# A change to a kernel

A Trainium2 kernel in raw Bass. Each change is traced through the code before it is run; then its result is given, and at the end why.

## The inputs

From the reference program:

~~~python
D_MODEL = 1024
BATCH = 1
SEQ = 1024
DEPTH = 1
DEC_BATCH = 1
DEC_SEQ = 256
PAST_LEN = 128
N_MEM = 256
EPS = 1e-6
HG_HEADS = 4
HG_DK = D_MODEL // 8
HG_DV = D_MODEL // 8
HG_WIDTH = HG_HEADS * HG_DV
HG_CHUNK = 64
DA_HEADS = 4
DA_DK = D_MODEL // 16
DA_DV = 2 * DA_DK
DA_WIDTH = DA_HEADS * DA_DV
Q_BLOCK = 128
MIX_WIDTH = HG_WIDTH + DA_WIDTH
IN_COLS = 3 * HG_HEADS * HG_DK + 2 * HG_HEADS * HG_DV + 2 * DA_HEADS * 2 * DA_DK + DA_HEADS * DA_DV
CA_HEADS = 4
CA_DH = D_MODEL // CA_HEADS
N_GROUPS = 4
EXP_PER_GROUP = 8
N_EXPERTS = N_GROUPS * EXP_PER_GROUP
TOP_K = 2
D_EXPERT = D_MODEL // 2
MOE_BLOCK = 128
kernel_name = 'hymba_hgrn2_diffattn_hmoe_encoder'
_drawn_inputs = setup_inputs
def setup_inputs(seed: int = 0) -> dict:
    key = jax.random.key(seed)
    ks = jax.random.split(key, 32)
    nrm = jax.random.normal
    f32 = jnp.float32
    def gain(k, shape):
        return 1.0 + 0.02 * nrm(k, shape, f32)
    return {
        'x_prompt': nrm(ks[0], (BATCH, SEQ, D_MODEL), f32),
        'x_sample': nrm(ks[1], (DEC_BATCH, DEC_SEQ, D_MODEL), f32),
        'mem_prompt': nrm(ks[2], (BATCH, N_MEM, D_MODEL), f32),
        'mem_sample': nrm(ks[3], (DEC_BATCH, N_MEM, D_MODEL), f32),
        'g_mix': gain(ks[4], (DEPTH, D_MODEL)),
        'w_in': nrm(ks[5], (DEPTH, D_MODEL, IN_COLS), f32) * D_MODEL ** -0.5,
        'hg_lb': 0.1 * nrm(ks[6], (DEPTH + 1, HG_HEADS * HG_DK), f32),
        'g_hg': gain(ks[7], (DEPTH, HG_HEADS * HG_DV)),
        'lam_q1': 0.1 * nrm(ks[8], (DEPTH, DA_DK), f32),
        'lam_k1': 0.1 * nrm(ks[9], (DEPTH, DA_DK), f32),
        'lam_q2': 0.1 * nrm(ks[10], (DEPTH, DA_DK), f32),
        'lam_k2': 0.1 * nrm(ks[11], (DEPTH, DA_DK), f32),
        'g_da': gain(ks[12], (DEPTH, DA_DV)),
        'w_out': nrm(ks[13], (DEPTH, MIX_WIDTH, D_MODEL), f32) * MIX_WIDTH ** -0.5,
        'g_ca': gain(ks[14], (DEPTH, D_MODEL)),
        'g_mem': gain(ks[15], (DEPTH, D_MODEL)),
        'w_cq': nrm(ks[16], (DEPTH, D_MODEL, D_MODEL), f32) * D_MODEL ** -0.5,
        'w_ckv': nrm(ks[17], (DEPTH, D_MODEL, 2 * D_MODEL), f32) * D_MODEL ** -0.5,
        'w_co': nrm(ks[18], (DEPTH, D_MODEL, D_MODEL), f32) * D_MODEL ** -0.5,
        'g_ffn': gain(ks[19], (DEPTH, D_MODEL)),
        'w_rg': nrm(ks[20], (DEPTH, D_MODEL, N_GROUPS), f32) * D_MODEL ** -0.5,
        'b_rg': 0.01 * nrm(ks[21], (DEPTH, N_GROUPS), f32),
        'w_re': nrm(ks[22], (DEPTH, D_MODEL, N_EXPERTS), f32) * D_MODEL ** -0.5,
        'b_re': 0.01 * nrm(ks[23], (DEPTH, N_EXPERTS), f32),
        'w_gate': nrm(ks[24], (DEPTH, N_EXPERTS, D_MODEL, D_EXPERT), f32) * D_MODEL ** -0.5,
        'w_up': nrm(ks[25], (DEPTH, N_EXPERTS, D_MODEL, D_EXPERT), f32) * D_MODEL ** -0.5,
        'w_down': nrm(ks[26], (DEPTH, N_EXPERTS, D_EXPERT, D_MODEL), f32) * D_EXPERT ** -0.5,
        'g_final': gain(ks[27], (D_MODEL,)),
    }
def setup_inputs(seed=0):
    import zlib
    import numpy as np
    out = dict(_drawn_inputs(seed))
    spreads = {}
    factors = {'hg_lb': 4.495,
     'g_hg': 3.741,
     'lam_k1': 5.238,
     'lam_q2': 5.681,
     'g_da': 3.013,
     'g_ca': 7.345,
     'g_mem': 6.88,
     'b_rg': 64.0,
     'b_re': 29.008,
     'g_final': 9.645,
     'g_ffn': 8.0}
    for name, (base, spread) in spreads.items():
        noise = np.random.default_rng([zlib.crc32(name.encode()), seed]).standard_normal(out[name].shape)
        drawn = base * np.exp(spread * noise) if base else spread * noise
        out[name] = __import__('jax').numpy.asarray(drawn.astype(out[name].dtype))
    for name, factor in factors.items():
        out[name] = (out[name] * factor).astype(out[name].dtype)
    return out
~~~

## The kernel

This version passes the check below. Parts that the changes do not touch are left out, as marked.

~~~python
import math
from contextlib import ExitStack
import concourse.bass as bass
from concourse import mybir
F32 = mybir.dt.float32
F32R = mybir.dt.float32r
I32 = mybir.dt.int32
U32 = mybir.dt.uint32
ALU = mybir.AluOpType
ACT = mybir.ActivationFunctionType
AX = mybir.AxisListType
ds = bass.ds
P = 128
D = 1024
KC = D // P
# ... lines 16 to 21 left out
HW = HEADS * P
# ... lines 23 to 42 left out
class Mem:
# ... lines 44 to 56 left out
    def over(self, name, address, shape, dt=F32):
        return self.nc.alloc_sbuf_tensor_at(f"{self.tag}_{name}", shape, dt, offset=address)
    def ps(self, name, shape, dt=F32):
        return self.stack.enter_context(self.nc.psum_tensor(f"{self.tag}_{name}", shape, dt))
    def sem(self, name):
        self.sems.append(self.nc.alloc_semaphore(f"{self.tag}_{name}"))
        return self.sems[-1]
# ... lines 64 to 83 left out
    at = 0
# ... lines 85 to 90 left out
        at = stop + 1
    for i in range(looped, pairs):
        pair(i, pairs_left=pairs - i)
def rows_of(sources, i, u):
    rows, tiles = sources[0]
# ... lines 96 to 103 left out
SILUS = ("q", "g")
SIGMOIDS = SILUS + GATES
CHUNKS_OF_PAIR = 5
def front(nc, tag, sources, gain, hg_lb, lam_vecs, ident, eps, lb, one_minus_lb, lb_minus_one, lam, weight, out,
          mem_sources, mem_gain, mem_split, mem_high, mem_low, at, w_out, out_split, w_next, next_split,
          first_x, first_x_in, head_start, where_i, landed):
    group_size = HW
    chunks = KC // 2
    tiles = NT // 2
    HALF = SEQ_P // 2
    HK = KC // 2
    steps = [(g, kind, j) for g, kind in enumerate(BY_TOKEN) for j in range(tiles)]
    NS = len(steps)
    first_step = [g * tiles for g in range(len(BY_TOKEN))]
    chunk_in_step = {first_step[g] + c: (g + 1) * chunks + c for g in range(len(BY_TOKEN) - 1) for c in range(chunks)}
# ... lines 119 to 127 stand in the diff
    gate_no = lambda p, c: CHUNKS_OF_PAIR * (p - first_gate) + c
    gate_chunks = CHUNKS_OF_PAIR * (sig_pairs - first_gate)
    S1, S3, S2, S4 = range(1, 5)
    with Mem(nc, tag) as m:
# ... lines 132 to 134 left out
        ss, rstd = m.sb("ss", [P, NT + mem_tiles]), m.sb("rstd", [P, NT + mem_tiles])
# ... lines 136 to 138 left out
        s_at = {S2: at + 32768, S4: at + 49152, S1: at + 81920, S3: at + 98304}
        s = {i: m.over(f"s{i}", s_at[i], [P, 2, HK, HALF], F32R) for i in s_at}
        s_raw = {i: m.over(f"s{i}_raw", s_at[i] + 4 * HK * HALF, [P, HK, HALF]) for i in s_at}
        w_low = (m.over("w_low0", at + 114688, [P, KC, group_size], F32R),
                 m.over("w_low1", at + 184320, [P, KC, group_size], F32R))
        w_high = (m.over("w_high0", at + 131072, [P, KC, group_size], F32R),
# ... lines 145 to 153 left out
        out_raw = m.over("out_raw", at + 90112, [P, 2, 2, group_size])
        out_low = m.over("out_low", at + 90112, [P, 2, 2, group_size], F32R)
        mem_tile = m.over("mem_tile", at + 98304, [P, 2, KC, P], F32R)
        out_high = m.over("out_high", at + 106496, [P, 2, 2, group_size], F32R)
        ones = m.over("ones", early, [DK, P])
        lb_rows, lb_e = (m.over(name, early + 4 * P + 32 * i, [P, 2, HEADS]) for i, name in enumerate(("lb_rows", "lb_e")))
        lb_top, lb_total, vecs, prods, lam_e = (m.over(name, early + 4 * P + 32 * (i + 2), shape) for i, (name, shape) in enumerate((
            ("lb_top", [P, HEADS]), ("lb_total", [P, HEADS]), ("vecs", [DK, 4]), ("prods", [DK, 2]), ("lam_e", [P, 2]))))
        first_pair_raw = m.over("first_pair_raw", at + 36864, [P, KC, 2 * P])
        pair_raw = m.over("pair_raw", at + 126976, [P, 2, KC, 2 * P])
        spread = m.over("spread", at + 163840, [P, 2, HK, P])
        slot = m.over("slot", at + 167936, [P, 8, 2, HK, P], F32R)
# ... lines 166 to 172 stand in the diff
        lam_ps = x_t[:, 0:2]
        bank = lambda i: acc[:, i // 3, i % 3 * HALF:(i % 3 + 1) * HALF]
        p1_ps, p2_ps, p6_ps, p5_ps, p7_ps, p3_ps, p4_ps = (bank(i) for i in (2, 5, 3, 0, 4, 1, 4))
        sample_ps = lambda p: x_t[:, p % 2 * HALF:(p % 2 + 1) * HALF]
        first_raw_in = [m.sem(f"first_raw_in{u}") for u in range(2)]
        w_in, acc_read, stored, x_in, out_in, out_stored = (
            [m.sem(f"{name}{u}") for u in range(2)] for name in ("w_in", "acc_read", "stored", "x_in", "out_in", "out_stored"))
        (out_high_done, out_low_done, next_in, next_high_done, mem_stored, mem_in, head_ones_done, ones_done, where_done,
         where_i_done, high_done, low_done, mm_done, clamp_done, sig_done, one_done) = (m.sem(name) for name in (
             "out_high_done", "out_low_done", "next_in", "next_high_done", "mem_stored", "mem_in", "head_ones_done",
             "ones_done", "where_done", "where_i_done", "high_done", "low_done", "mm_done", "clamp_done", "sig_done",
             "one_done"))
        (zero_done, ident_done, g_in, rstd_done, xn_done, turned, x_high_done, x_low_done, lb_in, lb_shifted, lb_exp_done,
# ... lines 186 to 192 stand in the diff
        (s_raw_done, s_high_done, s_ready, t_done, slot_high_done, slot_ready, slot_used, p1_ready, p1_copied, c11_done, u4_done,
         sample_ready, sample_copied, u2_done, u3_done, c22_done, c12_done, c21_done, part_clamp_done, part_sig_done,
         part_done, lf_done) = (m.sem(name) for name in (
             "s_raw_done", "s_high_done", "s_ready", "t_done", "slot_high_done", "slot_ready", "slot_used", "p1_ready",
             "p1_copied", "c11_done", "u4_done", "sample_ready", "sample_copied", "u2_done", "u3_done", "c22_done", "c12_done",
             "c21_done", "part_clamp_done", "part_sig_done", "part_done", "lf_done"))
# ... lines 199 to 213 left out
        def wait_pair_raw(eng, p):
            if p == 0:
                eng.wait_ge(first_pair_in, 16)
# ... lines 217 to 224 left out
        def out_rows(p, c, lf=False):
            kind, j = pairs[p]
# ... lines 227 to 240 left out
        with nc.Block() as block:
            @block.sync
            def _(sp):
# ... lines 244 to 261 left out
                def load_out(r):
                    if r < 2:
                        sp.wait_ge(xn_done, NT)
                        sp.wait_ge(turned, NT)
                    else:
                        sp.wait_ge(out_stored[r % 2], 32 * (r // 2))
                    sp.dma_start(out_raw[:, r % 2], w_out[r * P:(r + 1) * P, :].rearrange("p (a n) -> p a n", a=2)
                                 ).then_inc(out_in[r % 2], 16)
                def load_pair(p):
                    kind, j = pairs[p]
                    col = IN_GROUPS.index(kind) * group_size + j * 2 * P
# ... lines 273 to 276 left out
                    else:
                        sp.wait_ge(slot_ready, 8 * (p - 1))
# ... lines 279 to 291 stand in the diff
                        sp.dma_start(first_x[:, u, j].rearrange("p (h t) -> p h t", h=HEADS),
                                     rows[:, token].rearrange("(h p) t -> p h t", p=P)).then_inc(first_x_in[u], 16)
# ... lines 294 to 302 left out
                for n in range(tiles):
# ... lines 304 to 306 left out
                    if n == 1:
                        with nc.allow_non_contiguous_dma(reason="a few columns of 128 or 64 numbers"):
                            for r in range(2):
                                sp.dma_start(lb_rows[:, r], hg_lb[r].rearrange("(h p) -> p h", p=P)).then_inc(lb_in, 16)
                            for j, vec in enumerate(lam_vecs):
# ... lines 312 to 318 left out
                load_out(0)
                load_out(1)
                load_chunk(2 * chunks + 1)
                for j in range(1, mem_tiles):
# ... lines 323 to 338 stand in the diff
                    for part in range(2):
                        sp.dma_start((mem_high, mem_low)[u][:, part * HK:(part + 1) * HK].bitcast(F32),
                                     mem_split[u][:, part * HK:(part + 1) * HK]).then_inc(mem_in, 16)
                def store_last(c, done):
                    sp.wait_ge(done, last_pair + 1)
                    sp.dma_start(out_rows(last_pair, c), as_stored(chunk_of[:, c], c)).then_inc(landed, 16)
# ... lines 345 to 348 left out
            def _(act):
# ... lines 350 to 359 left out
                def round_x(t):
                    act.wait_ge(turned, t + 1)
                    act.activation(tokens_of(t, 0), by_k(x_t[:]), ACT.Copy).then_inc(x_high_done, 1)
# ... lines 363 to 371 left out
                def round_mem(j):
# ... lines 373 to 375 left out
                    act.activation(mem_tile[:, 0].rearrange("p k t -> p (k t)"), x_t[:], ACT.Copy).then_inc(x_high_done, 1)
                def round_chunk(c):
# ... lines 378 to 384 left out
                    act.activation(w_high[g % 2][:, 2 * kk:2 * kk + 2], chunk_raw(c), ACT.Copy).then_inc(high_done, 1)
                def wide_sigmoid(n):
                    act.wait_ge(clamp_done, silu_before[n] + 1)
                    act.activation(wide_sig[:], wide_sig[:], ACT.Exp, scale=-1.0)
                    act.drain()
                    act.activation(wide_sig[:], wide_sig[:], ACT.Ln, bias=one[:, 0:1])
                    act.drain()
                    act.activation(wide_sig[:], wide_sig[:], ACT.Exp, scale=-1.0).then_inc(sig_done, 1)
                def copy_out(n):
                    u = n % 2
                    act.wait_ge(mm_done, n + 1)
                    if n >= 2:
                        act.wait_ge(stored[u], 16 * (n // 2))
                    act.activation(staged[:, u, 0:2 * HW], acc[:, u, 0:2 * HW], ACT.Copy).then_inc(acc_read[u], 1)
                def round_out(r):
                    act.wait_ge(out_in[r % 2], 16 * (r // 2 + 1))
# ... lines 401 to 406 stand in the diff
                def round_slot(p, i):
                    if i == 0:
# ... lines 409 to 416 left out
                    act.activation(slot[:, i, 0], slot_source(p, i), ACT.Copy).then_inc(slot_high_done, 1)
                def round_next(p, i):
                    if p < last_pair:
                        round_slot(p + 1, i)
                def copy_p1(p):
# ... lines 422 to 424 left out
                    act.activation(partial[:, 0], p1_ps, ACT.Copy, scale=scale_of(p)).then_inc(p1_copied, 1)
                def copy_sample(p):
                    act.wait_ge(sample_ready, p + 1)
                    wait_chunk_free(act, p, 2)
                    act.activation(chunk_of[:, 2], sample_ps(p), ACT.Copy, scale=scale_of(p)).then_inc(sample_copied, 1)
                def sigmoid(p, c):
                    if not 0 <= p < sig_pairs:
                        return
                    n = chunk_no(p, c)
                    part = sig[:, n % 3]
                    act.wait_ge(part_clamp_done, n + 1)
                    act.activation(part, part, ACT.Exp, scale=-1.0)
                    act.drain()
                    act.activation(part, part, ACT.Ln, bias=one[:, 0:1])
                    act.drain()
                    act.activation(part, part, ACT.Exp, scale=-1.0).then_inc(part_sig_done, 1)
                    if pairs[p][0] in GATES:
                        g = gate_no(p, c)
                        act.drain()
                        if g == 0:
                            act.wait_ge(lb_done, 1)
                        if g >= 3:
                            act.wait_ge(lf_stored[g % 3], 16 * (g // 3))
                        for h, cols in heads_of(p, c):
                            done = act.activation(staged_lf[:, g % 3, cols], part[:, cols], ACT.Ln,
                                                  scale=one_minus_lb[:, h:h + 1], bias=lb[:, h:h + 1])
                        done.then_inc(lf_done, 1)
# ... lines 452 to 460 left out
                for n in range(tiles):
# ... lines 462 to 467 left out
                    copy_out(n)
# ... lines 469 to 476 left out
                for n, (g, kind, j) in enumerate(steps):
                    if n < tiles:
                        continue
                    if n in chunk_in_step:
                        round_chunk(chunk_in_step[n])
                    if first_mem < n <= first_mem + mem_tiles:
# ... lines 483 to 502 stand in the diff
                    copy_p1(p)
                    sigmoid(p - 1, 3)
                    sigmoid(p - 1, 4)
                    round_next(p, 0)
                    round_next(p, 1)
# ... lines 508 to 523 stand in the diff
            def _(dve):
                dve.memset(one[:], 1.0).then_inc(one_done, 1)
                dve.memset(ones[:], 1.0)
# ... lines 527 to 540 left out
                def low_mem(j):
                    dve.wait_ge(x_high_done, NT + j + 1)
                    dve.tensor_tensor(mem_tile[:, 1].rearrange("p k t -> p (k t)"), x_t[:],
                                      mem_tile[:, 0].rearrange("p k t -> p (k t)").bitcast(F32),
                                      ALU.subtract).then_inc(x_low_done, 1)
                def low_x(t):
                    dve.wait_ge(x_high_done, t + 1)
                    dve.tensor_tensor(tokens_of(t, 1), by_k(x_t[:]), tokens_of(t, 0).bitcast(F32),
                                      ALU.subtract).then_inc(x_low_done, 1)
                def subtract_chunk(c):
                    g, kk = divmod(c, chunks)
                    dve.wait_ge(high_done, c + 1)
                    dve.tensor_tensor(w_low[g % 2][:, 2 * kk:2 * kk + 2], chunk_raw(c),
                                      w_high[g % 2][:, 2 * kk:2 * kk + 2].bitcast(F32),
                                      ALU.subtract).then_inc(low_done, 1)
# ... lines 556 to 562 left out
                        dve.wait_ge(stored[u], 16 * (n // 2))
                    dve.tensor_tensor(staged[:, u, 0:2 * HW], acc[:, u, 0:2 * HW], wide_sig[:],
                                      ALU.mult).then_inc(acc_read[u], 1)
# ... lines 566 to 571 stand in the diff
                    dve.tensor_tensor(s_raw[i][:], h1, h2, sign)
                    dve.drain()
                    dve.tensor_tensor(s_raw[i][:], s_raw[i][:], l1, ALU.add)
                    dve.drain()
                    dve.tensor_tensor(s_raw[i][:], s_raw[i][:], l2, sign).then_inc(s_raw_done, 1)
                def low_s(i):
                    dve.wait_ge(s_high_done, i)
                    dve.drain()
                    dve.tensor_tensor(s[i][:, 1], s_raw[i][:], s[i][:, 0].bitcast(F32), ALU.subtract).then_inc(s_ready, 1)
                    dve.drain()
                def differences(p):
                    wait_pair_raw(dve, p)
                    dve.drain()
                    dve.tensor_tensor(spread[:, 0], weights_of(p, 0, 1), weights_of(p, 0, 0),
                                      ALU.subtract).then_inc(t_done, 1)
                    dve.drain()
                    dve.tensor_tensor(spread[:, 1], weights_of(p, 1, 1), spread[:, 0], ALU.subtract).then_inc(t_done, 1)
                    dve.drain()
                def low_slot(p, i):
                    dve.wait_ge(slot_high_done, 8 * p + i + 1)
                    dve.tensor_tensor(slot[:, i, 1], slot_source(p, i), slot[:, i, 0].bitcast(F32),
                                      ALU.subtract).then_inc(slot_ready, 1)
                def prepare(p, *which):
                    if p > last_pair:
                        return
                    for i in which:
                        if i == 1:
                            differences(p)
                        if i == 4:
                            dve.drain()
                            dve.tensor_tensor(spread[:, 1], weights_of(p, 1, 0), spread[:, 1], ALU.subtract)
                            dve.tensor_tensor(spread[:, 0], weights_of(p, 1, 1), weights_of(p, 0, 1),
                                              ALU.subtract).then_inc(t_done, 1)
                            dve.drain()
                            dve.sem_inc(t_done, 1)
                        low_slot(p, i)
# ... lines 608 to 646 left out
                def finish(p, c):
                    if not 0 <= p < sig_pairs:
                        return
                    n = chunk_no(p, c)
                    dve.wait_ge(part_sig_done, n + 1)
                    if pairs[p][0] in SILUS:
                        done = dve.tensor_tensor(chunk_of[:, c], chunk_of[:, c], sig[:, n % 3], ALU.mult)
                    else:
                        for h, cols in heads_of(p, c):
                            done = dve.tensor_scalar(chunk_of[:, c, cols], sig[:, n % 3, cols], lb_minus_one[:, h:h + 1],
                                                     one_minus_lb[:, h:h + 1], ALU.mult, ALU.add)
                    done.then_inc(part_done, 1)
# ... lines 659 to 680 left out
                dve.tensor_tensor(lb_rows[:], lb_rows[:], lb_top[:].unsqueeze(1).to_broadcast([P, 2, HEADS]),
                                  ALU.subtract).then_inc(lb_shifted, 1)
# ... lines 683 to 694 left out
                dve.tensor_tensor(lam[:], lam_e[:, 0:1], lam_e[:, 1:2], ALU.subtract)
                dve.drain()
                dve.tensor_scalar(lam[:], lam[:], LAM_INIT, None, ALU.add)
                for n, (g, kind, j) in enumerate(steps[:first_step[2]]):
                    if n < tiles:
# ... lines 700 to 702 left out
                    if first_mem < n <= first_mem + mem_tiles:
                        low_mem(n - first_mem - 1)
                    if first_mem <= n < first_mem + mem_tiles:
                        scale_mem(n - first_mem)
                    wide_silu(n)
                    for r in out_rounds.get(n, ()):
# ... lines 709 to 715 stand in the diff
                low_s(S1)
                prepare(0, 0, 1, 2, 3, 4, 5, 6, 7)
                low_s(S3)
                dve.wait_ge(where_i_done, 1)
                combine(S2, s[S1], top[:, 0], ALU.subtract)
                low_s(S2)
                dve.wait_ge(mm_done, NS - 1)
                combine(S4, top[:, 1], s[S2], ALU.subtract)
                low_s(S4)
                for p in range(len(pairs)):
                    finish(p - 1, 3)
                    prepare(p + 1, 0)
                    finish(p - 1, 4)
                    prepare(p + 1, 1)
# ... lines 730 to 750 stand in the diff
                    prepare(p + 1, 7)
            @block.tensor
            def _(pe):
# ... lines 754 to 818 left out
                for p in range(len(pairs)):
# ... lines 820 to 824 left out
                    if p < 2:
                        pe.wait_ge(x_low_done, NT + mem_tiles)
# ... lines 827 to 850 left out
                    by_column(4, p7_ps, s[S3]).then_inc(slot_used, 1)
# ... lines 852 to 864 left out
            def _(pool):
# ... lines 866 to 886 left out
                def mark_heads():
# ... lines 888 to 890 left out
                    for u, first in enumerate((0, P - 1)):
                        pool.memset(head_start[:, u].rearrange("p (h t) -> p h t", h=HEADS)[:, :, first:first + 1], 0.0)
                def store_out(r):
                    pool.wait_ge(out_low_done, r + 1)
# ... lines 895 to 900 stand in the diff
                        pool.dma_start(mem_split[part][:, :, j * P:(j + 1) * P],
                                       mem_tile[:, part].bitcast(F32)).then_inc(mem_stored, 16)
                for n, (g, kind, j) in enumerate(steps):
                    u = n % 2
                    if n == tiles:
                        find_where()
                    if first_mem < n <= first_mem + mem_tiles:
                        store_mem(n - first_mem - 1)
                    pool.wait_ge(acc_read[u], n // 2 + 1)
                    pool.dma_start(out[kind][j * 2 * P:(j + 1) * 2 * P, :].rearrange("(r p) c -> p r c", p=P),
                                   staged[:, u, 0:2 * HW].rearrange("p (r c) -> p r c", c=HW)).then_inc(stored[u], 16)
                    for r in out_rounds.get(n, ()):
                        store_out(r)
                def store_chunk(p, c):
                    kind, _ = pairs[p]
                    if kind in SIGMOIDS:
                        pool.wait_ge(part_done, chunk_no(p, c) + 1)
# ... lines 918 to 920 left out
                    if kind in GATES:
                        g = gate_no(p, c)
                        pool.wait_ge(lf_done, g + 1)
                        pool.dma_start(out_rows(p, c, True), as_stored(staged_lf[:, g % 3], c)).then_inc(lf_stored[g % 3], 16)
# ... lines 925 to 931 stand in the diff
CENTRE = LEVELS[-1] // 2 - 1
def hgrn(nc, tag, q_t, gates_t, v_rows, ident, o_fwd, o_bwd, weight, high, low, out_t, early_split, first_x, first_x_in,
# ... lines 934 to 949 left out
    with Mem(nc, tag) as m:
# ... lines 951 to 967 left out
        whole = m.sb("whole", [P, 2, HEADS])
# ... lines 969 to 975 left out
        w_in, w_stored = ([m.sem(f"{s}{u}") for u in range(2)] for s in ("w_in", "w_stored"))
        w_high_done, w_low_done, acc_ready, staged_done, later_in = (
            m.sem(s) for s in ("w_high_done", "w_low_done", "acc_ready", "staged_done", "later_in"))
        x_in, v_in = ([[m.sem(f"{s}{u}{d}") for d in range(2)] for u in range(2)] for s in ("x_in", "v_in"))
        o_stored = [m.sem(f"o_stored{u}") for u in range(2)]
        (scan_done, zeros_done, diff_done, decay_done, base_done, scores_ready, level_scores_done, s_done,
         kt_done, o_ready, o_done, state_done) = (
            m.sem(s) for s in (
# ... lines 984 to 988 left out
        with nc.Block() as block:
            @block.sync
            def _(sp):
# ... lines 992 to 1017 left out
                for n in range(-2, slots):
# ... lines 1019 to 1027 left out
                    if n == slots - 8:
                        sp.wait_ge(keys_landed, 16 * CHUNKS_OF_PAIR)
# ... lines 1030 to 1049 left out
            def _(act):
                act.preload_act_table_set(ACT_SET)
                def key_tokens(i, u):
                    act.wait_ge(scores_ready, ready(2 * i + u))
                    act.activation(by_head(s_t[:]), levels_ps, ACT.Copy).then_inc(level_scores_done, 1)
                    act.activation(k_tok[:], kt_ps[:], ACT.Copy).then_inc(kt_done, 1)
# ... lines 1056 to 1081 left out
                def round_weight(p):
# ... lines 1083 to 1085 left out
                    act.activation(w_high[p % 2][:], raw[p % 2][:], ACT.Copy).then_inc(w_high_done, 1)
                def stage(p):
# ... lines 1088 to 1090 left out
                    act.activation(staged[:, p % 2], acc[:, p % 2, 0:tokens], ACT.Copy).then_inc(staged_done, 1)
                def copy_out(i, u):
                    act.wait_ge(o_ready, ready(2 * i + u))
                    if i:
                        act.wait_ge(o_stored[u], 16 * i)
                    act.activation(o[:, u], o_ps[:], ACT.Copy).then_inc(o_done, 1)
# ... lines 1097 to 1113 left out
            def _(dve):
                dve.sem_inc(base_done, PRIME)
                def differences(i, u):
# ... lines 1117 to 1136 left out
                    dve.tensor_tensor(diff[:, u, centred].rearrange("p (g l) -> p g l", l=base), bv,
                                      bv[:, :, CENTRE:CENTRE + 1].to_broadcast([P, HW // base, base]),
                                      ALU.subtract).then_inc(diff_done, 1)
# ... lines 1140 to 1176 left out
                def split_low(p):
                    dve.wait_ge(w_high_done, p - 1)
                    dve.tensor_tensor(w_low[p % 2][:], raw[p % 2][:], w_high[p % 2][:].bitcast(F32),
                                      ALU.subtract).then_inc(w_low_done, 1)
# ... lines 1181 to 1264 left out
def attend_mix_query(nc, tag, dq_t, dk_t, dv_rows, g_da, lam, out_split, o_fwd, o_bwd, g_rows, mix, x_rows, g_hg, x1_out,
# ... lines 1266 to 1277 left out
    with Mem(nc, tag) as m:
# ... lines 1279 to 1289 left out
        at, end = {}, 0
# ... lines 1291 to 1323 left out
        of, ob, silu = (m.over(n, at[n], [P, 2, HW]) for n in ("of", "ob", "silu"))
# ... lines 1325 to 1343 left out
        kq_in = [None] + [m.sem(f"kq_in{h}") for h in range(1, HEADS)]
        stored, s_stored, x_stored, q_stored, heads_in, da_in, x_in, co_in, q_in = (
            [m.sem(f"{s}{u}") for u in range(2)] for s in (
                "stored", "s_stored", "x_stored", "q_stored", "heads_in", "da_in", "x_in", "co_in", "q_in"))
        (v_in, da_gain_in, s_qkv_in, where_done, bias_done, scores_ready, score_read, prob_done, attn_done,
         attn_t_ready, attn_t_done, o_ready, da_rstd_done, o_done, out_in) = (m.sem(s) for s in (
# ... lines 1350 to 1352 left out
        (s_bias_done, s_scores_ready, s_score_read, s_prob_done, s_attn_done, s_attn_t_ready, s_attn_t_done, s_o_ready,
         s_rstd_done, s_o_done) = (m.sem(s) for s in (
             "s_bias_done", "s_scores_ready", "s_score_read", "s_prob_done", "s_attn_done", "s_attn_t_ready",
             "s_attn_t_done", "s_o_ready", "s_rstd_done", "s_o_done"))
        (gain_in, ss_done, rstd_done, mixed_done, mt_ready, m_high_done, m_low_done, out_ready, x1_half_done, x1_done,
         next_rstd_done, xn_done, xt_ready, xt_high_done, xt_low_done) = (m.sem(s) for s in (
             "gain_in", "ss_done", "rstd_done", "mixed_done", "mt_ready", "m_high_done", "m_low_done", "out_ready",
             "x1_half_done", "x1_done", "next_rstd_done", "xn_done", "xt_ready", "xt_high_done", "xt_low_done"))
        q_high_done, q_low_done, q_ready, last_group_ready, staged_done, co_high_done, co_low_done = (
            m.sem(s) for s in ("q_high_done", "q_low_done", "q_ready", "last_group_ready", "staged_done", "co_high_done",
                               "co_low_done"))
        by_k = lambda t: t.rearrange("p (k t) -> p k t", k=KC)
        with nc.Block() as block:
# ... lines 1366 to 1440 left out
            def _(pool):
# ... lines 1442 to 1463 left out
                for n in range(N):
                    store_step(n)
                    if n < KC:
                        for part, split in enumerate((w_high, w_low)):
                            pool.dma_start(split[:, n], out_split[part, n * P:(n + 1) * P, :]).then_inc(out_in, 16)
# ... lines 1469 to 1490 left out
            def _(dve):
# ... lines 1492 to 1562 left out
                def prepare(t, part):
                    u = t % 2
                    dve.drain()
                    if part == 0:
                        if t == 0:
                            dve.wait_ge(gain_in, 32)
                        dve.wait_ge(heads_in[u], 48 * (t // 2 + 1))
                        dve.tensor_tensor(of[:, u], of[:, u], ob[:, u], ALU.add)
                    elif part == 1:
                        dve.tensor_tensor(sq[:], of[:, u], of[:, u], ALU.mult)
                    elif part == 2:
                        dve.tensor_reduce(ss[:], heads(sq[:]), AX.X, ALU.add).then_inc(ss_done, 1)
                    elif part == 3:
                        dve.tensor_tensor(gated[:], silu[:, u], gain[:], ALU.mult)
                    elif part == 4:
                        dve.tensor_tensor(gated[:], gated[:], of[:, u], ALU.mult)
                    else:
                        dve.wait_ge(rstd_done, t + 1)
                        if t >= 2:
                            dve.wait_ge(mt_ready, 2 * (t - 2) + 1)
                        dve.tensor_tensor(heads(mixed[:, u, 0:HW]), heads(gated[:]),
                                          rstd[:].unsqueeze(2).to_broadcast([P, HEADS, P]), ALU.mult).then_inc(mixed_done, 1)
# ... lines 1585 to 1590 left out
                def low_part(t, half):
# ... lines 1592 to 1594 left out
                    dve.tensor_tensor(m_low[:, t % 2, part].rearrange("p k t -> p (k t)"), mt_ps,
                                      m_high[:, t % 2, part].rearrange("p k t -> p (k t)").bitcast(F32),
                                      ALU.subtract).then_inc(m_low_done, 1)
# ... lines 1598 to 1608 left out
                def low_next(t):
                    dve.wait_ge(xt_high_done, t + 1)
                    dve.tensor_tensor(h_t[:, t, 1], by_k(xt_ps), h_t[:, t, 0].bitcast(F32),
                                      ALU.subtract).then_inc(xt_low_done, 1)
                def subtract_query(c):
# ... lines 1614 to 1616 left out
                    dve.tensor_tensor(q_low[:, c % 2], q_raw[:, c % 2], q_high[:, c % 2].bitcast(F32),
                                      ALU.subtract).then_inc(q_low_done, 1)
                def subtract_co(r):
                    dve.wait_ge(co_high_done, r + 1)
                    dve.tensor_tensor(w_low[:, r], co_raw[:, r % 2], w_high[:, r].bitcast(F32),
                                      ALU.subtract).then_inc(co_low_done, 1)
# ... lines 1623 to 1675 left out
            def _(act):
# ... lines 1677 to 1688 left out
                def copy_attention(n):
# ... lines 1690 to 1692 left out
                    act.activation(attn_t[:], attn_ps, ACT.Copy).then_inc(attn_t_done, 1)
# ... lines 1694 to 1720 left out
                def s_copy_attention(s):
# ... lines 1722 to 1724 left out
                    act.activation(s_attn_t[:], s_attn_ps, ACT.Copy).then_inc(s_attn_t_done, 1)
# ... lines 1726 to 1757 left out
                def round_next(t):
                    act.wait_ge(xt_ready, t + 1)
                    act.activation(h_t[:, t, 0], by_k(xt_ps), ACT.Copy).then_inc(xt_high_done, 1)
                def round_query(c):
# ... lines 1762 to 1764 left out
                    act.activation(q_high[:, c % 2], q_raw[:, c % 2], ACT.Copy).then_inc(q_high_done, 1)
# ... lines 1766 to 1770 left out
                def stage(c):
# ... lines 1772 to 1774 left out
                    act.activation(staged[:, c % 2], acc[c % 2][:, 0:T], ACT.Copy).then_inc(staged_done, 1)
# ... lines 1776 to 1788 left out
                def round_co(r):
                    act.wait_ge(co_in[r % 2], 16 * (r // 2 + 1))
                    act.activation(w_high[:, r], co_raw[:, r % 2], ACT.Copy).then_inc(co_high_done, 1)
# ... lines 1792 to 1856 left out
            def _(pe):
# ... lines 1858 to 1957 left out
                def queries(c, group):
                    first, size = TOKEN_GROUPS[group]
                    tiles = slice(first // P, (first + size) // P)
# ... lines 1961 to 1964 left out
                    pe.wait_ge(xt_low_done, tiles.stop)
# ... lines 1966 to 2007 left out
def cross_and_experts(nc, tag, q_t, q_landed, q, kv_t, keys, prompt_keys_in, early_values, prompt_values_in, x1_rows, co_high, co_low, co_at, ident, eps, x2_rows, g_ffn, w_rg, b_rg, w_re, b_re,
# ... lines 2009 to 2014 left out
    NB = MAX_BLOCKS
# ... lines 2016 to 2019 left out
    with Mem(nc, tag) as m:
# ... lines 2021 to 2040 left out
        before, ones = m.sb("before", [P, P]), m.sb("ones", [P, P])
# ... lines 2042 to 2059 left out
        expert_i, last_pair = m.sb("expert_i", [P, NB], I32), m.sb("last_pair", [P, 2], I32)
# ... lines 2061 to 2093 left out
        q_in, x1_in, stored, h_stored = ([m.sem(f"{s}{u}") for u in range(2)] for s in (
            "q_in", "x1_in", "stored", "h_stored"))
        keys_in, v_in = (prompt_keys_in, m.sem("keys_in")), (prompt_values_in, m.sem("v_in"))
        (route_in, router_done, out_half_ready, x2_half_done, gain_in, v_ready, v_done, scores_ready, top_done, exp_done, prob_done, pt_ready,
         pt_done, ot_ready, high_done, low_done, out_ready, x2_done, rstd_done, xn_done, nt_ready, nt_done,
         logit_ready, logit_done, both_done, shift_done, gate_exp_done, rank_ready, rank_done, cleared, tables,
         hot_done, table_ready, count_ready, slot_done, layout_done, over_done, over_ready, over_slot_done) = (m.sem(s) for s in (
# ... lines 2101 to 2106 left out
        w_in = {s: [m.sem(f"w_in_{s}{half}") for half in range(2)] for s in kinds}
        w_high_done, w_low_done, w_used = (
            {s: m.sem(f"{what}_{s}") for s in kinds} for what in ("w_high_done", "w_low_done", "w_used"))
# ... lines 2110 to 2125 left out
        def last_of(eng, before=0):
# ... lines 2127 to 2155 left out
        with nc.Block() as block:
            @block.sync
            def _(sp):
# ... lines 2159 to 2217 left out
                for at, s in enumerate(kinds):
                    tiles = min(4, NT - 4 * at)
# ... lines 2220 to 2292 left out
            def _(act):
# ... lines 2294 to 2365 left out
                def sigmoid(i, u):
                    act.wait_ge(clamp_done, 2 * i + u + 1)
                    act.activation(sig, sig, ACT.Exp, scale=-1.0)
                    act.drain()
                    act.activation(sig, sig, ACT.Ln, bias=one[:, 0:1])
                    act.drain()
                    act.activation(sig, sig, ACT.Exp, scale=-1.0).then_inc(sig_done, 1)
# ... lines 2373 to 2847 left out
def encoder(nc, x_prompt, x_sample, mem_prompt, mem_sample, g_mix, w_in, hg_lb, g_hg, lam_q1, lam_k1, lam_q2,
# ... lines 2849 to 2851 left out
        return nc.dram_tensor(name, shape, dt, kind="Internal").ap()
# ... lines 2853 to 2860 left out
    out_split = scratch("out_split", [2, D, D])
# ... lines 2862 to 2876 left out
            next_split = [(m.sb("next_raw", [P, KC, P]), m.sb("next_high", [P, KC, P], F32R),
                           m.sb("next_low", [P, KC, P], F32R))]
# ... lines 2879 to 2931 left out
~~~

## The check

Each version is built for the chip and then run in the instruction-level simulator with its race detector on. The run must end, and the outputs must be finite and agree with the reference within bounds. A version can fail by a data race, a semaphore race, a deadlock, NaN or inf, wrong values, a read of memory that it has not written, or a refusal by the build. The simulator fills memory that was never written with NaN and refuses most reads of bytes that still belong to an earlier tile.

## Change 1, to the kernel above

~~~diff
--- before.py
+++ after.py
@@ -119,9 +119,10 @@
     silu_before = [sum(kind in SILUS for _, kind, _ in steps[:n]) for n in range(NS)]
     mem_tiles = sum(n for _, n in mem_sources)
     first_mem = tiles
-    out_rounds = {tiles: (0, 1), tiles + 1: (2, 3), tiles + 2: (4,), tiles + 3: (5, 6), tiles + 4: (7,)}
+    out_rounds = {tiles + r: (r,) for r in range(tiles)}
     pairs = [(kind, j) for kind in BY_COLUMN for j in range(HEADS // 2)]
     last_pair = len(pairs) - 1
+    late_round = {last_pair - 3 + r: tiles + r for r in range(KC - tiles)}
     sig_pairs = sum(kind in SIGMOIDS for kind, _ in pairs)
     first_gate = sum(kind in SILUS for kind, _ in pairs)
     chunk_no = lambda p, c: CHUNKS_OF_PAIR * p + c
@@ -166,7 +167,10 @@
         partial = m.over("partial", at + 143360, [P, 2, HALF])
         sig = m.over("sig", at + 114688, [P, 3, HALF])
         staged_lf = m.over("staged_lf", at + 120832, [P, 3, HALF])
-        next_raw = m.over("next_raw", at + 114688, [P, 2, KC, P])
+        late_raw = m.over("late_raw", at + 114688, [P, 2, group_size])
+        late_low = m.over("late_low", at + 114688, [P, 2, group_size], F32R)
+        late_high = m.over("late_high", at + 118784, [P, 2, group_size], F32R)
+        next_raw = [m.over(f"next_raw{i}", at + (122880, 163840)[i], [P, KC, P]) for i in range(2)]
         chunk_of = staged[:].rearrange("p u t -> p (u t)").rearrange("p (c t) -> p c t", c=CHUNKS_OF_PAIR)
         acc = m.ps("acc", [P, 2, 1536])
         x_t = m.ps("x_t", [P, D])
@@ -186,7 +190,7 @@
          lb_done, vecs_in, prods_done, sums_done, lam_exp_done) = (m.sem(name) for name in (
              "zero_done", "ident_done", "g_in", "rstd_done", "xn_done", "turned", "x_high_done", "x_low_done",
              "lb_in", "lb_shifted", "lb_exp_done", "lb_done", "vecs_in", "prods_done", "sums_done", "lam_exp_done"))
-        first_pair_in = m.sem("first_pair_in")
+        first_pair_in, late_in, late_stored = (m.sem(name) for name in ("first_pair_in", "late_in", "late_stored"))
         pair_in = [m.sem(f"pair_in{u}") for u in range(2)]
         chunk_stored = [m.sem(f"chunk_stored{c}") for c in range(CHUNKS_OF_PAIR)]
         lf_stored = [m.sem(f"lf_stored{u}") for u in range(3)]
@@ -279,13 +283,18 @@
                     done = first_pair_in if p == 0 else pair_in[p % 2]
                     sp.dma_start(raw_of(p)[:] if p == 0 else raw_of(p),
                                  weight[:, col:col + 2 * P].rearrange("(k p) n -> p k n", p=P)).then_inc(done, 16)
-                def load_next():
-                    sp.wait_ge(part_done, CHUNKS_OF_PAIR * sig_pairs)
-                    for u in range(3):
-                        sp.wait_ge(lf_stored[u], 16 * ((gate_chunks - u + 2) // 3))
-                    for p in range(2):
-                        sp.dma_start(next_raw[:, p], w_next[:, p * P:(p + 1) * P].rearrange("(k p) n -> p k n", p=P)
-                                     ).then_inc(next_in, 16)
+                def load_late(r):
+                    if r == tiles:
+                        sp.wait_ge(part_done, CHUNKS_OF_PAIR * sig_pairs)
+                        for u in range(3):
+                            sp.wait_ge(lf_stored[u], 16 * ((gate_chunks - u + 2) // 3))
+                    else:
+                        sp.wait_ge(late_stored, 32 * (r - tiles))
+                    sp.dma_start(late_raw[:], w_out[r * P:(r + 1) * P, :].rearrange("p (a n) -> p a n", a=2)
+                                 ).then_inc(late_in, 16)
+                def load_next(p):
+                    sp.dma_start(next_raw[p][:], w_next[:, p * P:(p + 1) * P].rearrange("(k p) n -> p k n", p=P)
+                                 ).then_inc(next_in, 16)
                 def load_first_x(u):
                     token = slice(u * (T - P), u * (T - P) + P)
                     for j, rows in enumerate((out["q"], *out[GATES[u]])):
@@ -323,16 +332,20 @@
                     load_mem(j)
                     if 2 * chunks + 1 + j < 3 * chunks:
                         load_chunk(2 * chunks + 1 + j)
-                    load_out(2 * j)
-                    load_out(2 * j + 1)
+                    load_out(j + 1)
                 for p in range(len(pairs)):
                     load_pair(p)
-                load_next()
+                    if p == last_pair - 1:
+                        load_late(tiles)
+                load_next(0)
+                load_late(tiles + 1)
                 for c in range(CHUNKS_OF_PAIR):
                     sp.wait_ge(chunk_stored[c], 16 * sig_pairs)
                 sp.wait_ge(slot_ready, 8 * last_pair)
                 load_first_x(0)
+                load_late(tiles + 2)
                 sp.wait_ge(slot_ready, 8 * len(pairs))
+                load_next(1)
                 load_first_x(1)
                 for u in range(2):
                     sp.wait_ge(slot_used, 8 * last_pair + u + 1)
@@ -401,6 +414,9 @@
                     if r >= 2:
                         act.wait_ge(out_stored[r % 2], 32 * (r // 2))
                     act.activation(out_high[:, r % 2], out_raw[:, r % 2], ACT.Copy).then_inc(out_high_done, 1)
+                def round_late(r):
+                    act.wait_ge(late_in, 16 * (r - tiles + 1))
+                    act.activation(late_high[:], late_raw[:], ACT.Copy).then_inc(out_high_done, 1)
                 def round_s(i):
                     act.wait_ge(s_raw_done, i)
                     act.activation(s[i][:, 0], s_raw[i][:], ACT.Copy).then_inc(s_high_done, 1)
@@ -483,20 +499,20 @@
                         round_mem(n - first_mem - 1)
                     if first_mem <= n < first_mem + mem_tiles:
                         find_mem_rstd(n - first_mem)
+                    if kind in SILUS:
+                        wide_sigmoid(n)
+                    else:
+                        copy_out(n)
                     if n == first_step[2]:
                         round_s(S1)
                     if n == first_step[2] + 1:
-                        round_s(S3)
                         for i in range(8):
                             round_slot(0, i)
+                        round_s(S3)
                     if n == first_step[2] + 3:
                         round_s(S2)
                     if n == first_step[2] + 4:
                         round_s(S4)
-                    if kind in SILUS:
-                        wide_sigmoid(n)
-                    else:
-                        copy_out(n)
                     for r in out_rounds.get(n, ()):
                         round_out(r)
                 for p in range(len(pairs)):
@@ -508,16 +524,18 @@
                     sigmoid(p, 0)
                     round_next(p, 2)
                     round_next(p, 3)
+                    sigmoid(p, 1)
                     round_next(p, 4)
                     round_next(p, 5)
                     if p == last_pair:
                         act.wait_ge(next_in, 32)
                         act.wait_ge(slot_used, 8 * p + 3)
                         for i, (_, high_of, _) in enumerate(next_split):
-                            act.activation(high_of[:], next_raw[:, i], ACT.Copy).then_inc(next_high_done, 1)
+                            act.activation(high_of[:], next_raw[i][:], ACT.Copy).then_inc(next_high_done, 1)
                     copy_sample(p)
-                    sigmoid(p, 1)
                     round_next(p, 6)
+                    if p in late_round:
+                        round_late(late_round[p])
                     sigmoid(p, 2)
                     round_next(p, 7)
             @block.vector
@@ -566,6 +584,10 @@
                 def subtract_out(r):
                     dve.wait_ge(out_high_done, r + 1)
                     dve.tensor_tensor(out_low[:, r % 2], out_raw[:, r % 2], out_high[:, r % 2].bitcast(F32),
+                                      ALU.subtract).then_inc(out_low_done, 1)
+                def subtract_late(r):
+                    dve.wait_ge(out_high_done, r + 1)
+                    dve.tensor_tensor(late_low[:], late_raw[:], late_high[:].bitcast(F32),
                                       ALU.subtract).then_inc(out_low_done, 1)
                 def combine(i, first, second, sign):
                     (h1, l1), (h2, l2) = ([t[:, part].bitcast(F32) for part in range(2)] for t in (first, second))
@@ -709,7 +731,7 @@
                         subtract_out(r)
                 dve.wait_ge(turned, NT + mem_tiles)
                 for u in range(2):
-                    dve.wait_ge(out_stored[u], 32 * (KC // 2))
+                    dve.wait_ge(out_stored[u], 32 * ((tiles - u + 1) // 2))
                 combine(S1, bottom[:, 0], bottom[:, 1], ALU.add)
                 dve.wait_ge(mem_stored, 32 * mem_tiles)
                 combine(S3, top[:, 0], bottom[:, 0], ALU.subtract)
@@ -730,21 +752,23 @@
                     make_c11(p)
                     clamp(p, 0)
                     make_u2(p)
-                    finish(p, 0)
-                    prepare(p + 1, 2, 3)
                     make_u3(p)
                     make_c22_u4(p)
                     clamp(p, 1)
+                    prepare(p + 1, 2, 3)
+                    finish(p, 0)
                     prepare(p + 1, 4, 5)
                     clamp(p, 2)
                     if p == last_pair:
                         for i, (_, high_of, low_of) in enumerate(next_split):
                             dve.wait_ge(next_high_done, i + 1)
-                            dve.tensor_tensor(low_of[:], next_raw[:, i], high_of[:].bitcast(F32), ALU.subtract)
+                            dve.tensor_tensor(low_of[:], next_raw[i][:], high_of[:].bitcast(F32), ALU.subtract)
                     make_c12(p)
                     clamp(p, 3)
                     finish(p, 1)
                     prepare(p + 1, 6)
+                    if p in late_round:
+                        subtract_late(late_round[p])
                     make_c21(p)
                     clamp(p, 4)
                     finish(p, 2)
@@ -895,6 +919,11 @@
                     for part, split in enumerate((out_high, out_low)):
                         pool.dma_start(out_split[part, r * P:(r + 1) * P, :].rearrange("p (a n) -> p a n", a=2),
                                        split[:, r % 2].bitcast(F32)).then_inc(out_stored[r % 2], 16)
+                def store_late(r):
+                    pool.wait_ge(out_low_done, r + 1)
+                    for part, split in enumerate((late_high, late_low)):
+                        pool.dma_start(out_split[part, r * P:(r + 1) * P, :].rearrange("p (a n) -> p a n", a=2),
+                                       split[:].bitcast(F32)).then_inc(late_stored, 16)
                 def store_mem(j):
                     pool.wait_ge(x_low_done, NT + j + 1)
                     for part in range(2):
@@ -925,7 +954,10 @@
                 for p in range(last_pair):
                     for c in range(CHUNKS_OF_PAIR):
                         store_chunk(p, c)
+                    if p in late_round:
+                        store_late(late_round[p])
                 mark_heads()
+                pool.wait_ge(late_stored, 32 * len(late_round))
                 for c in range(CHUNKS_OF_PAIR):
                     pool.wait_ge(chunk_stored[c], 16 * last_pair)
 LEVELS = (64, 32, 16)
~~~

### Trace

1. Hunks in order.
- `out_rounds` becomes `{tiles + r: (r,)}`, and `late_round` maps pairs to the remaining rounds.
- `late_raw`, `late_low`, `late_high` and a split `next_raw` are placed.
- Semaphores `late_in` and `late_stored` are added.
- SP: `load_late`, `load_next(p)` and a new load order.
- ACT: `round_late`; `copy_out`/`wide_sigmoid` ahead of `round_s`; slots ahead of `round_s(S3)`; `sigmoid(p, 1)` earlier.
- DVE: `subtract_late`, new `out_stored` bounds, `make_u3`/`make_c22_u4` earlier, `finish(p, 0)` later.
- Pool: `store_late` and a final wait.

2. Sizes. T = 1280 gives NT = 10, tiles = 5, KC = 8, chunks = 4 and mem_tiles = 4. Three token groups give NS = 15 and first_step = [0, 5, 10]. Five column kinds (q, two gates, dq, dk) give 10 pairs, last_pair = 9, sig_pairs = 6 and 20 gate chunks. These come from the input widths, since the group lists are not printed. `out_rounds` = {5:(0), 6:(1), 7:(2), 8:(3), 9:(4)}, and `late_round` = {6:5, 7:6, 8:7}. Rounds 0..7 each appear once.

3. Do early loads match? `load_out(0)` and `load_out(1)`, then `load_out(j + 1)` for j = 1, 2, 3, give 0..4. Round 2 waits `out_stored[0]` ≥ 32, which is round 0 stored by Pool at n=5. Round 3 waits `out_stored[1]` ≥ 32 (n=6). Round 4 waits `out_stored[0]` ≥ 64 (n=7). Could SP block a load that those steps need? `load_mem(2)` and `load_chunk(11)` sit behind the n=5 store and are needed at n=7 and n=8. `load_mem(3)` sits behind the n=6 store and is needed at n=8. There is no cycle.

4. DVE runs n = 0..9, so it subtracts all five rounds. The bound `32 * ((tiles - u + 1) // 2)` is 96 for u=0 (rounds 0, 2, 4) and 64 for u=1 (rounds 1, 3). These are the full counts, so `combine(S1)` over 90112.. and `combine(S3)`, whose raw half at 106496..114688 covers `out_high`, both start after every store has landed.

5. ACT order at n=10..14. `copy_out(n)` waits `mm_done` and `stored`, and neither needs S. At n=11 the slots now precede `round_s(S3)`. DVE runs `combine(S3)`, `low_s(S1)`, `prepare(0, 0..7)`, `low_s(S3)`. S1 was rounded at n=10, each `low_slot` waits on a slot ACT rounds before S3, and `differences(0)` comes after slot 0. `low_s(S3)` waits `s_high_done` ≥ 2, met afterwards. Counts stay S1=1, S3=2, S2=3, S4=4. At n=14 `copy_out(14)` waits `mm_done` 15; PE needs only earlier `acc_read`, while `combine(S4)` waits 14. That closes.

6. Bytes of the late buffers, relative to `at`. `late_raw`/`late_low` take 114688..118784, `late_high` 118784..122880, `next_raw[0]` 122880..126976 and `next_raw[1]` 163840..167936. The first three cover exactly `sig` (..120832) and `staged_lf` (..126976). The last is exactly `spread`, since `slot` begins at 167936.

7. Is anything old still live there? `load_late(5)` waits `part_done` ≥ 30, so every `finish` has read `sig`. It also waits `lf_stored` ≥ 16*7, 16*7, 16*6, which matches chunks 0..19 mod 3. ACT's Ln reads of `sig` precede those stores. `load_next(0)` follows on the same SP stream, behind those waits. `clamp` is not printed; that it does nothing for pairs 6 and up is consistent with `sigmoid` and `finish`, which return there.

8. `spread` under `next_raw[1]`: the load follows `slot_ready` ≥ 80. `low_slot(9, 7)` is then complete, and each low follows its `slot_high_done`, so both readers are past. `prepare(10, ...)` returns at once. No later write of `spread` exists.

9. Late pipeline by hand.
- Round 5: DMA in, `late_in` 16. ACT at p=6 waits 16 and raises `out_high_done` to 6. DVE waits 6 and writes `late_low` in place over `late_raw` at equal element positions, then `out_low_done` 6. Pool waits 6, and two stores bring `late_stored` to 32.
- Round 6: SP waits 32, so both sources are free, including `late_high` for ACT by way of `late_in` 32.
- Round 7: waits 64, then `late_in` 48, `out_high_done` 8 and `late_stored` 96.
Only one load or one pair of stores is in flight, so no partial DMA count can satisfy a wait early. Pool ends on 96. The late operands are SBUF operands with the shapes of the early rounds.

10. Can the waits circle? `load_pair(8)` waits `slot_ready` 56, the end of p=5. `load_late(5)` then needs `finish(5, 4)`, early in p=6, and Pool's store of chunk (5,4). Neither depends on `round_late(5)`, which comes late in p=6. `load_pair(9)` needs 64 (end of p=6), after `subtract_late(5)`. `load_late(6)` needs `store_late(5)`, behind Pool's p=6 chunks, which DVE finishes before p=7's late round. `load_late(7)` needs 72, the end of p=7, and `late_stored` 64. `load_next(1)` needs 80, the end of p=8, and ACT wants `next_in` 32 only at p=9. `next_in` is read only at its full 32. No cycle.

11. Pair loop, three-deep `sig`. `clamp(p, c)` reuses the buffer of chunk n-3. `clamp(p,1)` reuses (p-1,3), finished at the top of the pair. `clamp(p,2)` reuses (p-1,4). `clamp(p,3)` reuses (p,0), and `finish(p, 0)` still precedes it. `clamp(p,4)` reuses (p,1), finished before. Finish and sigmoid orders both remain 3, 4 of the last pair, then 0, 1, 2, so `part_done`, `part_sig_done` and `lf_done` keep their meaning.

12. Does the earlier `sigmoid(p, 1)` hang ACT? It waits `clamp(p,1)`, now ahead of `prepare(p + 1, 2, 3)` on DVE. Between `clamp(p,0)` and it stand PE products of pair p, whose slots are ready. For gates it also waits the lf store of (p-1,3), which needs `finish(p - 1, 3)` at the top of the pair. `sigmoid(p,1)` now comes before `round_next(p,4)`, and DVE asks for slot 4 later. It closes.

13. `make_u2` is now directly followed by `make_u3`, probably a same-engine read of the partial sum. The Trainium skill's VectorE page says the pipeline flush alone does not make this safe. The bodies are left out. In the old order at p=9, `finish` and `prepare` both return without emitting anything, so the same two calls were already adjacent in checked code with the same dependence. The adjacency is not a new instruction sequence. `finish(p, 0)` moves further from `make_c11`, and `prepare(.., 4)` begins with a drain.

14. The addresses of `head_start` and `first_x` are not printed, so overlap with 122880..126976 or 163840..167936 cannot be excluded from the lines. Nothing shown indicates one.

15. Weighing: no printed line yields a race, cycle or wrong count. The riskiest new access is `load_late(5)` over `sig` while pairs still run. It is closed by its `part_done` and `lf_stored` waits. What remains is unseen placement. The forecast is a pass.

Verdict before the run: it passes the check (chance of passing: 84 in 100).

### Result

The version passed the check.

## Why change 1 passed

A near version failed with a data race:

~~~text
RaceCondition: Single-core race (core 0)
WRITE(front_out_raw_79) without proper synchronization with prior op WRITE(front_out_raw_79) that updates front_out_in0 to 48, but this WRITE only waited on front_out_in0 >= 32. Both are SDMA packets (numbered per (queue, engine) ring, over the whole run, in the order their producers registered them): prior is packets on HWDGE queue of SP (qSPDynamicHW) engines 0,1,2,3,4,5,6,7,8,9,10,11,12,13,14,15 (#38 on engine 0); current is packets on HWDGE queue of SP (qSPDynamicHW) engines 0,1,2,3,4,5,6,7,8,9,10,11,12,13,14,15 (#39 on engine 0): same ring (engine 0), but no packet from #38 up to (not inc [cut]
[cut]
~~~

From that version to this one:

~~~diff
--- before.py
+++ after.py
@@ -334,5 +334,4 @@
                         load_chunk(2 * chunks + 1 + j)
                     load_out(j + 1)
-                load_out(mem_tiles)
                 for p in range(len(pairs)):
                     load_pair(p)
~~~

The tight place is the two-slot `out_raw` ring while SP loads early rounds. `load_out(0)` and `load_out(1)` are followed by `load_out(j + 1)` for `j in range(1, mem_tiles)`. With mem_tiles = 4 that gives rounds 2, 3 and 4, so each of rounds 0 to 4 is loaded once. Reuse is safe because `sp.wait_ge(out_stored[r % 2], 32 * (r // 2))` waits for the stores of round r - 2. That bound is meaningful only if round r itself is not already loading.

The near version also had `load_out(mem_tiles)`, a second `load_out(4)`. The first one takes `front_out_in0` to 48, after rounds 0 and 2. The second repeats the wait `out_stored[0]` >= 64, already met, and writes the same slot. The message reports exactly this: two WRITEs of `front_out_raw` on SP's queue, the earlier raising `front_out_in0` to 48, the later ordered only after >= 32.

The rule that decides it is in the message and in the Trainium skill's DMA page: a DMA's write is not ordered after an earlier DMA's write merely by being on the same queue; a wait on the earlier one's completion semaphore before the later one is issued orders the two. Without the extra call, no second load of round 4 exists.

On a chip. No chip run of this version is shown, and a pass in the simulator leaves that open.

The trace in hindsight. The forecast was right. Step 3 decided it: it listed the loads as 0..4 and paired rounds 2, 3 and 4 with `out_stored` 32, 32 and 64, which is the property the near version breaks.

Step 10 has a false phrase: Pool's p=6 chunks, "which DVE finishes". Chunk 2 is written on ACT by `act.activation(chunk_of[:, 2], sample_ps(p), ...)`; the lack of a cycle still stands.

Step 2 took its counts from unprinted lists; the message's 48 on `front_out_in0` fits rounds 0, 2, 4. Step 7 on `clamp`, step 13 on `make_u2` and `make_u3`, and step 14 on the placement of `first_x` and `head_start` rested on left-out lines. The pass settles these for the simulator only.

To carry over. When rounds are redistributed over a DMA-loaded ring, list every load call, including those after the loop, and check that each round is loaded exactly once. A wait for the previous occupant's stores does not order two loads of the same round, even on one queue.
